# A change to a kernel

A Trainium2 kernel in Tile. Each change is traced through the code before it is run; then its result is given, and at the end why.

## The inputs

From the reference program:

~~~python
D_MODEL = 2048
BATCH = 1
SEQ = 256
DEPTH = 2
D_FF = 4 * D_MODEL
NORM_EPS = 1e-6
MLA_HEADS = 8
MLA_Q_RANK = 512
MLA_KV_RANK = 512
MLA_NOPE_DIM = 128
MLA_ROPE_DIM = 64
MLA_V_DIM = 128
ROPE_THETA = 10000.0
Q_BLOCK = 128
MOBA_HEADS = 8
MOBA_HEAD_DIM = 128
MOBA_BLOCK = 256
MOBA_TOPK = 3
MOBA_Q_CHUNK = 16
DIL_WINDOWS = (128, 512, 2048)
DIL_RATES = (1, 4, 16)
N_DIL = 3
DIL_HEADS_PER_GROUP = 4
DIL_HEAD_DIM = 128
SWA_Q_HEADS = 16
SWA_KV_HEADS = 2
SWA_HEAD_DIM = 64
SWA_WINDOW = 128
BAND = 128
EVEN_IN = MLA_Q_RANK + MLA_KV_RANK + MLA_ROPE_DIM + 3 * MOBA_HEADS * MOBA_HEAD_DIM
EVEN_OUT = MLA_HEADS * MLA_V_DIM + MOBA_HEADS * MOBA_HEAD_DIM
ODD_IN = 3 * N_DIL * DIL_HEADS_PER_GROUP * DIL_HEAD_DIM + (SWA_Q_HEADS + 2 * SWA_KV_HEADS) * SWA_HEAD_DIM
ODD_OUT = DIL_HEADS_PER_GROUP * DIL_HEAD_DIM + SWA_Q_HEADS * SWA_HEAD_DIM
kernel_name = "hybrid_mla_moba_dilated_swa_trunk"
_drawn_inputs = setup_inputs
def setup_inputs(seed: int = 0) -> dict:
    key = jax.random.key(seed)
    ks = jax.random.split(key, 15)
    n_even = (DEPTH + 1) // 2
    n_odd = DEPTH // 2
    f32 = jnp.float32
    def w(k, shape, fan_in):
        return jax.random.normal(k, shape, f32) * fan_in ** -0.5
    def gain(k, shape):
        return 1.0 + 0.05 * jax.random.normal(k, shape, f32)
    return {
        "x": jax.random.normal(ks[0], (BATCH, SEQ, D_MODEL), f32),
        "attn_norm": gain(ks[1], (DEPTH, D_MODEL)),
        "mlp_norm": gain(ks[2], (DEPTH, D_MODEL)),
        "w_up": w(ks[3], (DEPTH, D_MODEL, D_FF), D_MODEL),
        "w_down": w(ks[4], (DEPTH, D_FF, D_MODEL), D_FF),
        "ev_w_in": w(ks[5], (n_even, D_MODEL, EVEN_IN), D_MODEL),
        "ev_q_norm": gain(ks[6], (n_even, MLA_Q_RANK)),
        "ev_w_uq": w(ks[7], (n_even, MLA_Q_RANK, MLA_HEADS * (MLA_NOPE_DIM + MLA_ROPE_DIM)), MLA_Q_RANK),
        "ev_kv_norm": gain(ks[8], (n_even, MLA_KV_RANK)),
        "ev_w_ukv": w(ks[9], (n_even, MLA_KV_RANK, MLA_HEADS * (MLA_NOPE_DIM + MLA_V_DIM)), MLA_KV_RANK),
        "ev_w_out": w(ks[10], (n_even, EVEN_OUT, D_MODEL), EVEN_OUT),
        "od_w_in": w(ks[11], (n_odd, D_MODEL, ODD_IN), D_MODEL),
        "od_sinks": 0.5 * jax.random.normal(ks[12], (n_odd, SWA_Q_HEADS), f32),
        "od_w_out": w(ks[13], (n_odd, ODD_OUT, D_MODEL), ODD_OUT),
        "final_norm": gain(ks[14], (D_MODEL,)),
    }
def setup_inputs(seed=0):
    import zlib
    import numpy as np
    out = dict(_drawn_inputs(seed))
    spreads = {}
    factors = {'ev_q_norm': 8.0, 'ev_kv_norm': 5.621, 'od_sinks': 10.608}
    for name, (base, spread) in spreads.items():
        noise = np.random.default_rng([zlib.crc32(name.encode()), seed]).standard_normal(out[name].shape)
        drawn = base * np.exp(spread * noise) if base else spread * noise
        out[name] = __import__('jax').numpy.asarray(drawn.astype(out[name].dtype))
    for name, factor in factors.items():
        out[name] = (out[name] * factor).astype(out[name].dtype)
    return out
~~~

## The kernel

This version passes the check below. Parts that the changes do not touch are left out, as marked.

~~~python
import math
from contextlib import ExitStack
import numpy as np
import concourse.bass as bass
import concourse.tile as tile
from concourse import mybir
from concourse._compat import with_exitstack
F32 = mybir.dt.float32
F32R = mybir.dt.float32r
BF16 = mybir.dt.bfloat16
AF = mybir.ActivationFunctionType
OP = mybir.AluOpType
X = mybir.AxisListType.X
P = 128
T = 256
D = 2048
KT = D // P
# ... lines 18 to 20 left out
RAW_BUFS, HI_BUFS, LO_BUFS = 3, 5, 4
def slopes(n):
    return [float(2.0 ** (-8.0 * (i + 1) / n)) for i in range(n)]
class Jobs:
    def __init__(self, budget):
        self.t, self.budget = 0, budget
        self.jobs, self.done, self.owner = [], set(), {}
    def spawn(self, gen, keys=(), delay=0, pe=0.0):
        job = [gen, self.t + delay, pe, False, None]
        self.jobs.append(job)
        for k in keys:
            self.owner[k] = job
    def step(self, job):
        job[3] = True
        try:
            delay, pe, *ready = next(job[0])
            job[1], job[2], job[4] = self.t + delay, pe, ready[0] if ready else None
        except StopIteration:
            self.jobs.remove(job)
        job[3] = False
    def need(self, key):
        rounds = 0
        while key not in self.done:
            last = self.owner[key]
            for job in list(self.jobs):
                if job in self.jobs and not job[3]:
                    self.step(job)
                if key in self.done or job is last and rounds < 8:
                    break
            rounds += 1
    def tick(self):
        used = 0.0
        for job in list(self.jobs):
            while job in self.jobs and job[1] <= self.t:
                if job[4] and not job[4]():
                    break
                if job[2] and used and used + job[2] > self.budget:
                    break
                used += job[2]
                self.step(job)
        self.t += 1
    def drain(self):
        while self.jobs:
            self.step(self.jobs[0])
class Ring:
    def __init__(self, jobs, bufs):
        self.jobs, self.bufs, self.keys = jobs, bufs, []
    def full(self):
        return len(self.keys) >= self.bufs and self.keys[-self.bufs] not in self.jobs.done
    def take(self, key):
        if self.full():
            self.jobs.need(self.keys[-self.bufs])
        self.keys.append(key)
class Unit:
    def __init__(self, load):
        self.load, self.users, self.raw = load, 0, None
class Chunk:
    def __init__(self, unit, kts, views, prep=None, prods=()):
        self.unit, self.kts, self.views, self.prep, self.prods = unit, kts, views, prep, prods
        unit.users += 1
class Block:
    def __init__(self, kind, chunks, mov, done, tiles=2, take=None, extra=None):
        self.extra = extra
        self.kind, self.chunks, self.mov, self.done, self.tiles = kind, chunks, mov, done, tiles
        self.total = len(chunks) if kind == "S" else sum(len(c.kts) for c in chunks)
        self.take = take
        self.count, self.ps = 0, None
@with_exitstack
def trunk(ctx, tc, x, attn_norm, mlp_norm, w_up, w_down, ev_w_in, ev_q_norm, ev_w_uq, ev_kv_norm,
          ev_w_ukv, ev_w_out, od_w_in, od_sinks, od_w_out, final_norm, c_perm, c_rope, c_dist, out):
    nc = tc.nc
# ... lines 92 to 98 stand in the diff
    need = jobs.need
    act = nc.scalar.activation
    tt = nc.vector.tensor_tensor
    stt = nc.vector.scalar_tensor_tensor
    mm = nc.tensor.matmul
# ... lines 104 to 110 stand in the diff
        act(dst[:, :, 0:T], src, AF.Copy, scale=scale)
        tt(dst[:, :, T:], src, f32(dst[:, :, 0:T]), op=OP.subtract)
    xr = x.rearrange("b (t p) d -> p (b t) d", p=P)
    xin, early = [], []
    NG = 72
    gT = res.tile([P, NG], F32, name="gT")
    g_both = tmp.tile([P, 2, P], F32, name="t", bufs=3)
    g_first, g_rest = g_both[0:16, 0], g_both[0:56, 1]
    rows = "l (k p) -> (l k) p"
    nc.scalar.dma_start(g_first, attn_norm[0:1].rearrange(rows, p=P))
# ... lines 121 to 123 left out
    ident, perm = misc[:, 0], misc[:, 1]
    warm = tmp.tile([P, 512], BF16, name="t", bufs=3)
    nc.vector.memset(warm, 0.0)
    ones = res.tile([P, 2], F32, name="ones")
    nc.vector.memset(ones, 1.0)
    nc.vector.tensor_scalar(ident, jp, 0.0, None, op0=OP.is_equal)
    nc.gpsimd.dma_start(g_rest[0:16], attn_norm[1:2].rearrange(rows, p=P))
    nc.gpsimd.dma_start(g_rest[16:48], mlp_norm.rearrange(rows, p=P))
    nc.gpsimd.dma_start(g_rest[48:52], ev_q_norm.rearrange(rows, p=P))
    nc.gpsimd.dma_start(g_rest[52:56], ev_kv_norm.rearrange(rows, p=P))
# ... lines 134 to 141 stand in the diff
        if "warm" not in st:
            st["warm"] = banks()[:, 0]
        ps = st["warm"]
        for _ in range(n):
            mm(ps, warm[:, 0:P], warm, start=True, stop=True)
    def load_x(b):
        nc.sync.dma_start(xin[b], xr[:, :, b * T:(b + 1) * T])
    def gains(src, n, c):
        ps = side()
        nc.tensor.transpose(ps[:, 0:n], src, ident[0:n, 0:n])
# ... lines 152 to 155 left out
    xs_all = res.tile([P, KT, 2 * T], F32R, name="xs")
    def new_phase():
        st["acc"] = res.tile([P, 2, T], F32, name="acc", bufs=1)
        st["n"] = st.get("n", 0) + 1
    def make_xs(b, g0):
        xs = xs_all[:, 2 * b:2 * b + 2]
        for j in range(2):
            g = gT[:, g0 + 2 * b + j:g0 + 2 * b + j + 1]
            act(xs[:, j, 0:T], xT[b][:, j], AF.Copy, scale=g)
            stt(xs[:, j, T:], xT[b][:, j], g, f32(xs[:, j, 0:T]), op0=OP.mult, op1=OP.subtract)
        jobs.done.add(("xs", st["n"], b))
        squares(b)
    def squares(b):
        acc = st["acc"]
        if b == 0:
            act(acc, xT[b], AF.Square)
        else:
            t = temp()
            act(t, xT[b], AF.Square)
            tt(acc, acc, t, op=OP.add)
            if b == 7:
                tt(acc[:, 0], acc[:, 0], acc[:, 1], op=OP.add)
    def sum_squares(acc, ms, size):
        ps = side()
        for tok in range(2):
            mm(ps[:, tok:tok + 1], acc[:, 0, tok * P:(tok + 1) * P], ones[:, 0:1], start=True, stop=True)
        nc.vector.tensor_scalar(ms, ps[:, 0:2], 1.0 / size, EPS, op0=OP.mult, op1=OP.add)
    def broadcast(r, rB):
        ps = side()
        for tok in range(2):
            nc.tensor.transpose(ps[:, tok * P:(tok + 1) * P], r[:, tok:tok + 1].to_broadcast([P, P]), ident)
        act(rB, ps[:, 0:T], AF.Copy)
    def norm_job(n, power, fill_ms=None):
        acc = st["acc"]
# ... lines 190 to 199 left out
        st["r"] = r
        yield 1, 1
        rB = res.tile([P, T], F32, name="rB", bufs=2)
        broadcast(r, rB)
        st["rB"] = rB
        jobs.done.add(("rB", n))
    def start_norm(power, fill_ms=None):
        n = st["n"]
        jobs.spawn(norm_job(n, power, fill_ms), keys=[("rB", n)], delay=2, pe=1)
# ... lines 209 to 216 left out
        jobs.spawn(x_job(b, g0, power), keys=[("xs", st["n"], b)])
        jobs.step(jobs.owner[("xs", st["n"], b)])
    def xs_of(n):
        def mov(kt):
            need(("xs", n, kt // 2))
            return xs_all[:, kt]
        return mov
    def w_chunks(w, c0, groups, width=512):
        view = w.rearrange("(k p) c -> p k c", p=P)
        parts = [[] for _ in range(width // T)]
        for ks in groups:
            n = len(ks)
            def load(raw, a=ks[0], n=n):
                nc.sync.dma_start(raw[:, 0:n * width].rearrange("p (k c) -> p k c", c=width),
                                  view[:, a:a + n, c0:c0 + width])
            unit = Unit(load)
            for i, part in enumerate(parts):
                def views(raw, dst, n=n, i=i):
                    return [(dst[:, 0:n * T].rearrange("p (k c) -> p k c", c=T),
                             raw[:, 0:n * width].rearrange("p (k c) -> p k c", c=width)[:, :, i * T:(i + 1) * T])]
                part.append(Chunk(unit, ks, views))
        return parts
    def fours(n):
        return [list(range(k, k + 4)) for k in range(0, n, 4)]
# ... lines 241 to 243 left out
    def evac(ps, dst, scale=None, rB=None):
# ... lines 245 to 253 left out
    def scores(pairs, dist, cs, u):
        for h in range(2):
            ps = side()
            n = len(pairs[h])
            for i, (q, k) in enumerate(pairs[h]):
                mm(ps[:, 0:P], q[:, 0:P], k[:, 0:P], start=(i == 0), stop=(i == n - 1))
            for i, (q, k) in enumerate(pairs[h]):
                mm(ps[:, P:3 * P], q[:, P:T], k, start=(i == 0), stop=(i == n - 1))
            stt(u[:, h], dist, cs[h], ps[:, 0:3 * P], op0=OP.mult, op1=OP.add)
# ... lines 263 to 269 left out
    def normalise(u, rl):
        for h in range(2):
            nc.vector.tensor_scalar(u[:, h, 0:P], u[:, h, 0:P], rl[:, 0, h:h + 1], None, op0=OP.mult)
            nc.vector.tensor_scalar(u[:, h, P:], u[:, h, P:], rl[:, 1, h:h + 1], None, op0=OP.mult)
    def transpose_p(u):
        for h in range(2):
            ps = side()
            for i in range(3):
                nc.tensor.transpose(ps[:, i * P:(i + 1) * P], u[:, h, i * P:(i + 1) * P], ident)
            act(u[:, h], ps[:, 0:3 * P], AF.Copy)
    def att_job(pool, ring, pairs, dist, cs, v, dst, key, sink=None, wait=None):
        while ring.full():
            yield 1, 2, lambda: not ring.full()
        ring.take(key)
# ... lines 284 to 289 left out
        if sink is not None:
            nsk = sink.unsqueeze(1).to_broadcast([P, 2, 2])
            tt(nm, nm, nsk, op=OP.min)
            e = pool.tile([P, 2, 2], F32, name="e", bufs=4)
            tt(e, nm, nsk, op=OP.subtract)
# ... lines 295 to 299 left out
        if sink is not None:
            tt(l, l, e, op=OP.add)
# ... lines 302 to 312 left out
        if late:
            yield 1, 1
        dst = dst()
        ps = side()
        n = dst.shape[1]
        for h in range(2):
            o = ps[:, (h % n) * T:(h % n + 1) * T]
            mm(o, v[0](h, 0), u[:, h, 0:T], start=(n == 2 or h == 0), stop=False)
            mm(o[:, P:T], v[0](h, 1), u[:, h, T:3 * P], start=False, stop=(n == 2 or h == 1))
        split_into(dst, ps[:, 0:n * T].rearrange("p (n t) -> p n t", t=T))
# ... lines 323 to 329 stand in the diff
    def consume(block, i, hi, lo):
        if block.kind == "S":
            return consume_products(block, i, hi, lo)
        if block.ps is None:
            block.ps = (block.take or banks)()
        ps, tiles, kts = block.ps, block.tiles, block.chunks[i].kts
        hi = hi[:, 0:len(kts) * tiles * P].rearrange("p (k c) -> p k c", c=tiles * P)
        lo = lo[:, 0:len(kts) * tiles * P].rearrange("p (k c) -> p k c", c=tiles * P)
        if block.kind == "N":
            order = [(n, tok) for n in range(len(kts)) for tok in range(2)]
        elif block.kind == "last" and block.count + len(kts) == block.total:
            order = [(n, j) for j in range(tiles) for n in range(len(kts))]
        else:
            order = [(n, j) for n in range(len(kts)) for j in range(tiles)]
        if block.extra and block.count + len(kts) == block.total:
            block.extra(ps)
        for n, j in order:
            m = block.mov(kts[n])
            first, last = block.count + n == 0, block.count + n == block.total - 1
            if block.kind == "N":
                o = ps[:, j, 0:T]
                xh, xl = m[:, j * P:(j + 1) * P], m[:, T + j * P:T + (j + 1) * P]
                mm(o, xh, hi[:, n], start=first, stop=False)
                mm(o, xh, lo[:, n], start=False, stop=False)
                mm(o, xl, hi[:, n], start=False, stop=last)
# ... lines 355 to 363 stand in the diff
                mm(ps[j], lo[:, n, c], m[:, 0:T], start=False, stop=last)
            else:
                if not last:
                    mm(ps[:, j], hi[:, n, c], m, start=first, stop=False)
                mm(ps[:, j, 0:T], lo[:, n, c], m[:, 0:T], start=False, stop=False)
                if last:
                    mm(ps[:, j], hi[:, n, c], m, start=False, stop=True)
        block.count += len(kts)
        if block.count == block.total:
            block.done(ps)
    def consume_products(block, i, hi, lo):
# ... lines 375 to 394 stand in the diff
        if block.count == block.total:
            block.done("s1", block.ps["s1"])
    def even_mixer():
        g_attn, g_mlp = 0, 32
        pool_ctx = ExitStack()
        E = {}
        phase = {}
        def open_pool():
            open_banks(pool_ctx, "even_ps")
            pool = E["pool"] = pool_ctx.enter_context(tc.tile_pool(name="even", bufs=1, reuse_waits="tile"))
            early.extend(pool.tile([P, 512], F32, name="mla", bufs=rings["mla"].bufs) for _ in range(2))
# ... lines 406 to 418 left out
        def qkv(key, name="qkv"):
            rings[name].take(key)
            return E["pool"].tile([P, 2, T], F32, name=name, bufs=rings[name].bufs)
        n0 = 1
        mov = xs_of(n0)
        def lat_done(name, b, g0):
            def done(ps):
                lat = E[name, b] = qkv(name)
                evac(ps, lat)
                if b == 1:
                    jobs.spawn(lat_job(name, g0), keys=[name], delay=2)
            return done
        def lat_job(name, g0):
            pool = E["pool"]
            while not jobs.done >= ({("rB", n0)} if name == "latq" else {("rB", n0), "latq sums"}):
                yield 1, 0
            acc = E["pool"].tile([P, 2, T], F32, name="lacc", bufs=1)
            for b in range(2):
                lat = E[name, b]
                tt(lat, lat, st["rB"][:, None, :].to_broadcast([P, 2, T]), op=OP.mult)
                if b == 0:
                    act(acc, lat, AF.Square)
                else:
                    t = temp()
                    act(t, lat, AF.Square)
                    tt(acc, acc, t, op=OP.add)
                    tt(acc[:, 0], acc[:, 0], acc[:, 1], op=OP.add)
# ... lines 446 to 449 left out
            jobs.done.add(name + " sums")
# ... lines 451 to 453 left out
            rB = tmp.tile([P, T], F32, name="lrB", bufs=1)
            broadcast(r, rB)
            for b in range(2):
                lat = E[name, b]
                for j in range(2):
                    stt(lat[:, j], lat[:, j], gT[:, g0 + 2 * b + j:g0 + 2 * b + j + 1], rB,
                        op0=OP.mult, op1=OP.mult)
# ... lines 461 to 469 left out
        first = [[0], [1], [2, 3], [4, 5], [6, 7]] + fours(KT)[2:]
# ... lines 471 to 476 left out
        def kpe_views(a):
            def views(raw, dst):
                dv = dst.rearrange("p (k d c) -> p k d c", d=2, c=64)
                rv = raw[:, a * 64:(a + 8) * 64].rearrange("p (k c) -> p k c", c=64)
                return [(dv[:, :, d], rv) for d in range(2)]
# ... lines 482 to 493 left out
        def kpe_done(ps):
# ... lines 495 to 500 left out
            def job():
                rotate(kp, 1, [(slice(0, 64), E["kA"][0:64].unsqueeze(1)),
                               (slice(64, 128), E["kB"][64:128].unsqueeze(1))])
                jobs.done.add("kpe")
                yield 1, 0
            jobs.spawn(job(), keys=["kpe"], delay=2, pe=1)
        unit = Unit(kpe_load)
        add(Block("T", [Chunk(unit, list(range(a, a + 8)), kpe_views(a)) for a in (0, 8)], mov, kpe_done, tiles=1))
# ... lines 509 to 511 left out
        def dst(i):
# ... lines 513 to 517 left out
        def moba(pr):
            S = {"v": []}
# ... lines 520 to 523 left out
            def dk(ps):
                q, k = S["q"], qkv(("scores", key))
                evac(ps, k, rB=st["rB"])
                jobs.spawn(att_job(E["pool"], rings["u"], [[(q[:, h], k[:, h])] for h in range(2)], E["dist"][:, 0],
                                   [-sl8[2 * pr + h] for h in range(2)], S["v"], lambda: dst(4 + pr), key, wait="mla done" if pr >= 2 else None),
                           keys=[key, ("scores", key)], delay=2, pe=2)
# ... lines 530 to 538 left out
        def cut(view, pr, width, a, b):
            def views(raw, dst):
                rv = raw[:, 0:8 * width].rearrange("p (k h c) -> p k h c", h=2, c=width)
                return [(dst[:, 0:8 * (b - a)].rearrange("p (k h c) -> p k h c", h=2, c=b - a), rv[:, :, :, a:b])]
            return views
        def mla(pr):
            S = {"v": []}
# ... lines 546 to 551 left out
            def d_rope(ps):
# ... lines 553 to 556 left out
                def job():
                    rotate(qp, 1, [(slice(0, P), qp)])
                    jobs.done.add(("qp", pr))
                    yield 1, 0
# ... lines 561 to 564 left out
            def dk(ps):
                q, k = S["q"], qkv(("scores", key), "mla")
                evac(ps, k)
                def job():
                    def ready():
                        return jobs.done >= {"kpe", ("qp", pr)}
                    while not ready():
                        yield 1, 2, ready
                    qp = S["qp"][:, 0]
                    yield from att_job(E["pool"], rings["u"], [[(q[:, 0], k[:, 0]), (qp, E["kA"])],
                                                               [(q[:, 1], k[:, 1]), (qp, E["kB"])]], E["dist"][:, 1],
                                       [-1.0, -1.0], S["v"], lambda: dst(pr), key)
                    if pr == 3:
                        jobs.done.add("mla done")
# ... lines 579 to 584 left out
            return [Block("T", [Chunk(u_q, kl, cut(uq, pr, 192, 128, 192))], lat_mov("latq"), d_rope, tiles=1),
                    Block("T", [Chunk(u_q, kl, cut(uq, pr, 192, 0, 128))], lat_mov("latq"), dq),
                    Block("T", [Chunk(u_kv, kl, cut(ukv, pr, 256, 0, 128))], lat_mov("latkv"), dk),
                    Block("N", [Chunk(u_kv, kl, cut(ukv, pr, 256, 128, 256))], lat_mov("latkv"), dv)]
        for half in range(2):
# ... lines 590 to 610 left out
    def odd_mixer():
        g_mlp = 48
        n0 = 3
        pool_ctx = ExitStack()
        E = {}
        mov = xs_of(n0)
        ring_u = Ring(jobs, 2)
        def open_pool():
            open_banks(pool_ctx, "odd_ps")
            pool = E["pool"] = pool_ctx.enter_context(tc.tile_pool(name="odd", bufs=1, reuse_waits="tile"))
# ... lines 621 to 634 left out
        def kv_done(ps):
# ... lines 636 to 638 left out
            def job():
                nc.vector.tensor_copy(E["kA"][0:64], kv[0:64, 0])
                nc.vector.tensor_copy(E["kB"][64:128], kv[64:128, 0])
                s = side()
                for tok in range(2):
                    nc.tensor.transpose(s[:, tok * P:(tok + 1) * P], kv[:, 1, tok * P:(tok + 1) * P], ident)
                sv = s[:, 0:T].rearrange("p (t c) -> p t c", c=P)
                act(E["vA"][:, :, 0:64], sv[:, :, 0:64], AF.Copy)
                act(E["vB"][:, :, 64:128], sv[:, :, 64:128], AF.Copy)
                jobs.done.add("skv")
                yield 1, 0
# ... lines 650 to 652 left out
        def swa(ii):
            view = od_w_in.rearrange("(k p) c -> p k c", p=P)
            chunks = [[], []]
            for ks in fours(KT):
# ... lines 657 to 661 left out
                unit = Unit(load)
                for h in range(2):
                    def views(raw, dst, h=h):
                        rv = raw.rearrange("p (k v h g c) -> p k v h g c", k=4, v=2, h=2, g=2)
                        dv = dst.rearrange("p (k g v c) -> p k g v c", k=4, g=2, v=2)
                        return [(dv[:, :, g], rv[:, :, :, h, g]) for g in range(2)]
                    chunks[h].append(Chunk(unit, ks, views))
            def done(h):
                def f(ps):
# ... lines 671 to 674 left out
                    for hh in range(2):
# ... lines 676 to 678 left out
                        jobs.spawn(att_job(E["pool"], ring_u, [[(q[:, hh], E["kA"])], [(q[:, hh], E["kB"])]],
# ... lines 680 to 682 left out
                                   keys=[("od", j)], delay=2, pe=2)
# ... lines 684 to 689 left out
        def dil(sp):
            S = {}
# ... lines 692 to 737 left out
            def dv(g):
                def done(ps):
                    v = S["v", g] = tile_("qd", [P, 2, T], 6)
                    for tok in range(2):
                        act(v[:, tok], ps[:, tok, 0:T], AF.Copy, scale=st["r"][:, tok:tok + 1])
                    if g == 2:
                        jobs.spawn(pv_job(), keys=[("oc", sp)], delay=1, pe=2)
                return done
            def pv_job():
                need(("dp", sp))
                ps = side()
                o = ps.rearrange("p (h t) -> p h t", t=T)
                for h in range(2):
                    for g in range(3):
                        v, u = S["v", g], S["u", g]
                        mm(o[:, h], v[:, 0, h * P:(h + 1) * P], u[:, h, 0:T], start=(g == 0), stop=False)
                        mm(o[:, h, P:T], v[:, 1, h * P:(h + 1) * P], u[:, h, T:3 * P], start=False, stop=(g == 2))
# ... lines 755 to 760 left out
        for g, i in [(g, i) for g in range(3) for i in range(2)] + [(g, 2) for g in range(3)]:
            c = w_chunks(od_w_in, 1536 * i + 512 * g, fours(KT))
            pair(Block(A[i][0], c[0], mov, A[i][1](g)), Block(B[i][0], c[1], mov, B[i][1](g)))
        def o_chunks(c0):
            parts = w_chunks(od_w_out, c0, [list(range(4))])
            extra = [[], []]
            for a in (0, 4):
                def load(raw, a=a):
                    rv = raw.rearrange("p (k c) -> p k c", c=512)
# ... lines 770 to 773 left out
                unit = Unit(load)
                for i in range(2):
                    extra[i].append(Chunk(unit, [4 + a + k for k in range(4)], parts[i][0].views))
            return [e + p for e, p in zip(extra, parts)]
# ... lines 778 to 780 left out
                return oC[kt // 2][:, kt % 2]
            need(("od", kt - 4))
            return oD[kt - 4][:, 0]
        out_proj(o_chunks, o_mov, g_mlp)
        return open_pool, pool_ctx.close
    def mlp(layer, last):
        n0 = 2 + 2 * layer
        mov = xs_of(n0)
        g_next = 16
        pool_ctx = ExitStack()
# ... lines 791 to 796 stand in the diff
            for i in range(2):
                c = slice(i * D // 2, (i + 1) * D // 2)
# ... lines 799 to 817 stand in the diff
                    h = E["pool"].tile([P, 7, 2 * P], F32R, name="hs", bufs=2 * nb)
# ... lines 819 to 824 stand in the diff
                        tt(r[:, 5], r[:, 4], r[:, 1], op=OP.subtract)
                        tt(r[:, 7], r[:, 3], r[:, 5], op=OP.subtract)
                        act(h[:, :, 0:P], r[:, 1:8], AF.Copy)
                        tt(h[:, :, P:], r[:, 1:8], f32(h[:, :, 0:P]), op=OP.subtract)
# ... lines 829 to 835 stand in the diff
            chunks = []
            for a in range(0, W // P, 4):
                def load(raw, a=a):
                    nc.sync.dma_start(raw.rearrange("p (k c) -> p k c", c=512), view[:, a:a + 4, c0:c0 + 512])
                unit = Unit(load)
# ... lines 841 to 888 stand in the diff
            g = hs["sum", cb] = E["pool"].tile([P, 2, 2, T], F32, name="sum", bufs=2)
            for tok, half, src in ((0, 0, p4), (0, 1, p7), (1, 0, p2), (1, 1, p3)):
                nc.gpsimd.dma_start(g[:, tok, half], src)
            jobs.done.add(("sum", cb))
        def add_sums(b):
            def f(ps):
                need(("sum", b // 2))
                g = hs["sum", b // 2]
                for j in range(2):
                    o = ps[j] if isinstance(ps, list) else ps[:, j]
                    for tok in range(2):
                        mm(o[:, tok * P:(tok + 1) * P], g[:, tok, b % 2, j * P:(j + 1) * P], ident,
                           start=False, stop=False)
            return f
        def down_done(b):
            def f(ps):
# ... lines 905 to 911 stand in the diff
                else:
                    x_done(b, g_next, 2)
            return f
        def eights(w, c0, n):
            view = w.rearrange("(k p) c -> p k c", p=P)
            chunks = []
            for a in range(0, n, 8):
                def load(raw, a=a):
                    nc.sync.dma_start(raw.rearrange("p (k c) -> p k c", c=T), view[:, a:a + 8, c0:c0 + T])
                unit = Unit(load)
                for h in range(2):
                    def views(raw, dst, h=h):
                        return [(dst, raw[:, h * 1024:(h + 1) * 1024])]
# ... lines 925 to 933 stand in the diff
                return hs[grp, pr]
            blocks = [Block("S", product_chunks(down[grp * W:(grp + 1) * W], cb * 512), mov, products_done(grp, cb))
                      for cb in range(4)]
            return [(block, i) for block in blocks for i in range(len(block.chunks))]
        stream.extend(up_list(0))
        for grp in range(NGRP - 1):
            s, u = product_list(grp), up_list(grp + 1)
            for i in range(len(u)):
                stream.extend(s[2 * i:2 * i + 2] + u[i:i + 1])
        def h_mov(kt):
            need(("h", layer, NGRP - 1, kt // 2))
            return hs[NGRP - 1, kt // 2][:, kt % 2]
        wd = down[FF - W:]
        for b in range(8):
            if last and b == 7:
                add(Block("last", eights(wd, b * T, W // P), h_mov, lambda ps: last_block(E, ps), take=take_last,
                          extra=add_sums(b)))
            else:
                add(Block("U", eights(wd, b * T, W // P), h_mov, down_done(b), take=take_up, extra=add_sums(b)))
        return open_pool, pool_ctx.close
    def final_block(E, b):
        if b == 0:
            new_phase()
            st["o"] = res.tile([P, 2, D], F32, name="xs")
        def job():
            yield 2, 1
            squares(b)
            if b == 6:
                acc = st["acc"]
                tt(acc[:, 0], acc[:, 0], acc[:, 1], op=OP.add)
            ps = side()
            pv = ps.rearrange("p (t c) -> p t c", c=T)
            for tok in range(2):
                for j in range(2):
                    nc.tensor.transpose(pv[:, tok, j * P:(j + 1) * P], xT[b][:, j, tok * P:(tok + 1) * P], ident)
            fn = E["fn"](b * T, T)
            tt(st["o"][:, :, b * T:(b + 1) * T], pv, fn[:, None, :].to_broadcast([P, 2, T]), op=OP.mult)
        jobs.spawn(job())
        jobs.step(jobs.jobs[-1])
    def last_block(E, ps):
        jobs.drain()
        o, acc, xl = st["o"], st["acc"], xT[7]
        t, sq = temp(), temp()
        for j in range(2):
# ... lines 978 to 984 stand in the diff
        def turn_out(j):
            for tok in range(2):
                nc.tensor.transpose(turn[:, j * T + tok * P:j * T + (tok + 1) * P], xl[:, j, tok * P:(tok + 1) * P], ident)
            c0 = 7 * T + j * P
            tt(o[:, :, c0:c0 + P], turn[:, j * T:(j + 1) * T].rearrange("p (t c) -> p t c", c=P),
               E["fn"](c0, P)[:, None].to_broadcast([P, 2, P]), op=OP.mult)
        add_up(acc[:, 0], True, False)
        turn_out(0)
        add_up(sq[:, 0], False, False)
        add_up(sq[:, 1], False, True)
        ms = tmp.tile([P, 2], F32, name="ms", bufs=2)
        nc.vector.tensor_scalar(ms, sums[:, :, 0], 1.0 / D, EPS, op0=OP.mult, op1=OP.add)
# ... lines 997 to 1000 left out
        W = D // 4
        for q in range(4):
            c = slice(q * W, (q + 1) * W)
            nc.vector.tensor_scalar(o[:, 0, c], o[:, 0, c], r[:, 0:1], None, op0=OP.mult)
            act(o[:, 1, c], o[:, 1, c], AF.Copy, scale=r[:, 1:2])
# ... lines 1006 to 1008 left out
    for f in (even_mixer, lambda: mlp(0, False), odd_mixer, lambda: mlp(1, True)):
        a = len(stream)
        phases.append((a,) + tuple(f()))
    starts = {p[0]: i for i, p in enumerate(phases)}
    total = len(stream)
    his, los = {}, {}
    units = []
    for block, c in stream:
        if block.chunks[c].unit not in units[-2:]:
            units.append(block.chunks[c].unit)
    at = {"load": 0, "free": 0, "hi": 0, "lo": 0}
    def load_to(n):
        while at["load"] < min(n, len(units)):
            unit = units[at["load"]]
            n = at["load"]
            unit.raw = early[n] if n < len(early) else wts.tile([P, 2048], F32, name="raw", bufs=RAW_BUFS)
            unit.load(unit.raw)
            at["load"] += 1
    def views(i, dst):
        block, c = stream[i]
        chunk = block.chunks[c]
        return chunk.views(chunk.unit.raw, dst)
    def hi_to(n):
        while at["hi"] < min(n, total):
            i = at["hi"]
            his[i] = wts.tile([P, 1024], F32R, name="hi", bufs=HI_BUFS)
            prep = stream[i][0].chunks[stream[i][1]].prep
            if prep:
                prep()
            for d, r in views(i, his[i]):
                act(d, r, AF.Copy)
            at["hi"] += 1
    def lo_to(n):
        while at["lo"] < min(n, total):
            i = at["lo"]
            los[i] = wts.tile([P, 1024], F32R, name="lo", bufs=LO_BUFS)
            for (d, r), (h, _) in zip(views(i, los[i]), views(i, his[i])):
                tt(d, r, f32(h), op=OP.subtract)
            at["lo"] += 1
            unit = stream[i][0].chunks[stream[i][1]].unit
            unit.users -= 1
            if unit.users == 0:
                at["free"] += 1
                load_to(max(at["free"], len(early)) + RAW_BUFS)
# ... lines 1053 to 1055 left out
    def chunk(i):
        block, c = stream[i]
# ... lines 1058 to 1072 left out
        act(h, x_k, AF.Copy, scale=g)
# ... lines 1074 to 1115 left out
    for i in range(START):
        chunk(i)
        blocks = beside.get(i, [])
# ... lines 1119 to 1127 left out
    jobs.spawn(x_sums(), keys=["sums"], delay=3)
# ... lines 1129 to 1135 left out
        block, c = stream[i]
# ... lines 1137 to 1143 left out
def _constants():
    perm = np.eye(P, dtype=np.float32)[np.arange(P) ^ 32]
    half = 32
# ... lines 1147 to 1157 left out
def kernel(**inputs):
# ... lines 1159 to 1163 left out
    for name in _INS + list(consts):
# ... lines 1165 to 1168 left out
        args.append(nc.dram_tensor(name, a.shape, mybir.dt.from_np(a.dtype), kind="ExternalInput").ap())
# ... lines 1170 to 1174 left out
~~~

## The check

Each version is built for the chip and then run in the instruction-level simulator with its race detector on. The run must end, and the outputs must be finite and agree with the reference within bounds. A version can fail by a data race, a semaphore race, a deadlock, NaN or inf, wrong values, a read of memory that it has not written, or a refusal by the build. The simulator fills memory that was never written with NaN and refuses most reads of bytes that still belong to an earlier tile. Tile gives a tile its slot at its first write; tiles of one tag take their slots in the order in which the code first writes them, while other ready work may be reordered; a deadlock over slots is found when the kernel is built.

## Change 1, to the kernel above

~~~diff
--- before.py
+++ after.py
@@ -92,7 +92,6 @@
     wts = ctx.enter_context(tc.tile_pool(name="wts", bufs=1))
     res = ctx.enter_context(tc.tile_pool(name="res", bufs=1))
     tmp = ctx.enter_context(tc.tile_pool(name="tmp", bufs=1))
-    psum = ctx.enter_context(tc.tile_pool(name="psum", bufs=1, space=bass.MemoryType.PSUM))
     dram = ctx.enter_context(tc.tile_pool(name="dram", bufs=1, space=bass.MemoryType.DRAM))
     ctx.enter_context(tc.manual_schedule())
     jobs = Jobs(2)
@@ -104,7 +103,7 @@
     def f32(ap):
         return ap.bitcast(F32)
     def side():
-        return psum.tile([P, 512], F32, name="side", bufs=2)
+        return st["side"]()
     def temp():
         return tmp.tile([P, 2, T], F32, name="t", bufs=3)
     def split_into(dst, src, scale=1.0):
@@ -134,8 +133,9 @@
     nc.gpsimd.dma_start(perm, c_perm)
     st = {}
     def open_banks(pool_ctx, name):
-        st["banks"] = pool_ctx.enter_context(
+        pool = st["banks"] = pool_ctx.enter_context(
             tc.tile_pool(name=name, bufs=1, space=bass.MemoryType.PSUM, reuse_waits="tile"))
+        st["side"] = lambda: pool.tile([P, 512], F32, name="side", bufs=2)
     def banks(name="mm", bufs=3):
         return st["banks"].tile([P, 2, 512], F32, name=name, bufs=bufs)
     def keep_warm(n):
@@ -323,7 +323,7 @@
         jobs.done.add(key)
     stream = []
     X11, X22, X12, S1, S2, S3, S4 = range(7)
-    HOME = {1: ("s0", 0), 2: ("s0", 1), 3: ("s0", 2), 5: ("s1", 0), 7: ("s1", 1), 6: ("s1", 2), 4: ("s1", 3)}
+    HOME = {1: ("s0", 0), 2: ("s0", 1), 3: ("s0", 2), 8: ("s0", 3), 5: ("s1", 0), 7: ("s1", 1), 6: ("s1", 2), 4: ("s1", 3)}
     def add(block):
         for i in range(len(block.chunks)):
             stream.append((block, i))
@@ -355,9 +355,10 @@
                 continue
             c = slice(j * P, (j + 1) * P)
             if block.kind == "U":
-                mm(ps[:, j], hi[:, n, c], m[:, 0:T], start=first and j == 0, stop=False)
-                mm(ps[:, j], hi[:, n, c], m[:, T:], start=False, stop=False)
-                mm(ps[:, j], lo[:, n, c], m[:, 0:T], start=False, stop=last and j == 1)
+                o = ps[:, j, 0:T]
+                mm(o, hi[:, n, c], m[:, 0:T], start=first, stop=False)
+                mm(o, hi[:, n, c], m[:, T:], start=False, stop=False)
+                mm(o, lo[:, n, c], m[:, 0:T], start=False, stop=last)
             elif block.kind == "last":
                 mm(ps[j], hi[:, n, c], m[:, 0:T], start=first, stop=False)
                 mm(ps[j], hi[:, n, c], m[:, T:], start=False, stop=False)
@@ -375,20 +376,17 @@
         chunk = block.chunks[i]
         if block.ps is None:
             block.ps = {}
-        n = len(chunk.prods)
-        hi = hi[:, 0:n * 2 * T].rearrange("p (o q c) -> p o q c", q=2, c=T)
-        lo = lo[:, 0:n * 2 * T].rearrange("p (o q c) -> p o q c", q=2, c=T)
-        for o, (a, prod) in enumerate(chunk.prods):
+        for o, (m, a, pr, prod) in enumerate(chunk.prods):
             half, at = HOME[prod]
             if half not in block.ps:
                 block.ps[half] = banks(half, 1)
             ps = block.ps[half].rearrange("p b c -> p (b c)")[:, at * T:(at + 1) * T]
-            for q, pr in enumerate(chunk.kts):
-                x = block.mov(pr)
-                first, last = block.count < 4 and q == 0, block.count >= block.total - 4 and q == 1
-                mm(ps, x[:, a, 0:P], hi[:, o, q], start=first and at % 2 == 0, stop=False)
-                mm(ps, x[:, a, 0:P], lo[:, o, q], start=False, stop=False)
-                mm(ps, x[:, a, P:], hi[:, o, q], start=False, stop=last and (at % 2 == 1 or prod == 3))
+            bank = [(c, n) for c, ch in enumerate(block.chunks) for n, pd in enumerate(ch.prods)
+                    if HOME[pd[3]][0] == half and HOME[pd[3]][1] // 2 == at // 2]
+            x, w = block.mov(pr), slice(m * T, (m + 1) * T)
+            mm(ps, x[:, a, 0:P], hi[:, w], start=(i, o) == bank[0], stop=False)
+            mm(ps, x[:, a, 0:P], lo[:, w], start=False, stop=False)
+            mm(ps, x[:, a, P:], hi[:, w], start=False, stop=(i, o) == bank[-1])
         block.count += 1
         if block.count == block.total - 2:
             block.done("s0", block.ps["s0"])
@@ -791,6 +789,11 @@
         E = {}
         def open_pool():
             open_banks(pool_ctx, f"mlp{layer}_ps")
+            turn = [0]
+            def free_half():
+                turn[0] ^= 1
+                return banks(f"s{turn[0]}", 1)[:, 0]
+            st["side"] = free_half
             E["pool"] = pool_ctx.enter_context(tc.tile_pool(name=f"mlp{layer}", bufs=1, reuse_waits="tile"))
         def load_gain():
             fn = [E["pool"].tile([P, D // 2], F32, name=n) for n in ("w13", "w24")]
@@ -799,19 +802,23 @@
                 nc.gpsimd.dma_start(fn[i], final_norm[c].unsqueeze(0).to_broadcast([P, D // 2]))
             E["fn"] = lambda c0, n: fn[c0 // (D // 2)][:, c0 % (D // 2):c0 % (D // 2) + n]
         NGRP = 8
+        PLAIN = (3,)
         W = FF // NGRP
         nb = W // T
         up, down = w_up[layer], w_down[layer]
-        sums = [dram.tile([P, 7 * T], F32, name=f"sums{layer}_{cb}") for cb in range(4)]
+        sums = [dram.tile([P, 8 * T], F32, name=f"sums{layer}_{cb}") for cb in range(4)]
         hs = {}
         def take_up():
-            return st["banks"].tile([P, 2, T], F32, name="up", bufs=2)
+            return banks("up", 2)
         def take_last():
-            return [banks(f"s{j}", 1)[:, 0, 0:T] for j in range(2)]
+            ps = banks("up", 2)
+            return [ps[:, j, 0:T] for j in range(2)]
         def up_done(grp, b):
             def f(ps):
                 t = temp()
-                act(t, ps, AF.Relu)
+                act(t, ps[:, :, T:], AF.Copy)
+                tt(t, ps[:, :, 0:T], t, op=OP.add)
+                act(t, t, AF.Relu)
                 r = E["pool"].tile([P, 8, P], F32, name="hr", bufs=1)
                 act(r[:, 0:4].rearrange("p (j k) t -> p j (k t)", j=2), t, AF.Square)
                 def job():
@@ -819,6 +826,9 @@
                     if grp == NGRP - 1:
                         h = h.rearrange("p o t -> p (o t)")[:, 0:4 * T].rearrange("p (j t) -> p j t", j=2)
                         split_into(h, r[:, 0:4].rearrange("p (j k) t -> p j (k t)", j=2))
+                    elif b in PLAIN:
+                        act(h[:, 0:4, 0:P], r[:, 0:4], AF.Copy)
+                        tt(h[:, 0:4, P:], r[:, 0:4], f32(h[:, 0:4, 0:P]), op=OP.subtract)
                     else:
                         tt(r[:, 4], r[:, 0], r[:, 2], op=OP.add)
                         tt(r[:, 6], r[:, 1], r[:, 0], op=OP.subtract)
@@ -829,7 +839,7 @@
                     hs[grp, b] = h
                     jobs.done.add(("h", layer, grp, b))
                     yield 1, 0
-                jobs.spawn(job(), keys=[("h", layer, grp, b)], delay=1)
+                jobs.spawn(job(), keys=[("h", layer, grp, b)], delay=b % 2)
             return f
         def product_chunks(wd, c0):
             view = wd.rearrange("(k p) c -> p k c", p=P)
@@ -841,48 +851,75 @@
                 made = {}
                 def blocks(raw):
                     return raw.rearrange("p (q k h c) -> p q k h c", q=2, k=2, c=T)
-                def four(t):
-                    return t.rearrange("p (o q c) -> p o q c", o=2, q=2)
-                def prep13(unit=unit, made=made):
+                def prep13(unit=unit, made=made, nq=sum(a // 2 + q not in PLAIN for q in range(2))):
                     w = blocks(unit.raw)
-                    t = made[13] = E["pool"].tile([P, 1024], F32, name="w13")
-                    tt(four(t), w[:, :, :, 1].rearrange("p q k c -> p k q c"),
-                       w[:, :, 0].rearrange("p q h c -> p h q c"), op=OP.subtract)
-                def prep24(unit=unit, made=made):
+                    t = made[13] = E["pool"].tile([P, 1024], F32, name="w13")[:, 0:2 * nq * T]
+                    tt(t.rearrange("p (o q c) -> p o q c", o=2, q=nq), w[:, 0:nq, :, 1].rearrange("p q k c -> p k q c"),
+                       w[:, 0:nq, 0].rearrange("p q h c -> p h q c"), op=OP.subtract)
+                def prep24(unit=unit, made=made, nq=sum(a // 2 + q not in PLAIN for q in range(2))):
                     w = blocks(unit.raw)
-                    t = made[24] = E["pool"].tile([P, 1024], F32, name="w24")
-                    tt(four(t)[:, 0], four(made[13])[:, 1], w[:, :, 0, 0], op=OP.add)
-                    tt(four(t)[:, 1], w[:, :, 1, 0], four(t)[:, 0], op=OP.subtract)
-                def plain(raw, dst):
-                    return [(four(dst), blocks(raw)[:, :, :, 0].rearrange("p q k c -> p k q c"))]
-                def single(raw, dst):
-                    return [(dst[:, 0:512].rearrange("p (q c) -> p q c", q=2), blocks(raw)[:, :, 1, 1])]
-                def of(name, made=made):
-                    return lambda raw, dst: [(dst, made[name])]
-                ks = [a // 2, a // 2 + 1]
-                chunks += [Chunk(unit, ks, plain, prods=((X11, 1), (X12, 2))),
-                           Chunk(unit, ks, single, prods=((S4, 3),)),
-                           Chunk(unit, ks, of(13), prep13, ((S1, 5), (S3, 7))),
-                           Chunk(unit, ks, of(24), prep24, ((S2, 6), (X22, 4)))]
+                    t = made[24] = E["pool"].tile([P, 1024], F32, name="w24")[:, 0:2 * nq * T]
+                    t2, t4 = (t.rearrange("p (o q c) -> p o q c", o=2, q=nq)[:, i] for i in range(2))
+                    t3 = made[13].rearrange("p (o q c) -> p o q c", o=2, q=nq)[:, 1]
+                    tt(t2, t3, w[:, 0:nq, 0, 0], op=OP.add)
+                    tt(t4, w[:, 0:nq, 1, 0], t2, op=OP.subtract)
+                def views_of(*parts, made=made):
+                    def views(raw, dst):
+                        at, out = 0, []
+                        for n, src in parts:
+                            out.append((dst[:, at * T:(at + n) * T].rearrange("p (o c) -> p o c", c=T), src(blocks(raw))))
+                            at += n
+                        return out
+                    return views
+                def column(w):
+                    return w[:, :, :, 0].rearrange("p q k c -> p (q k) c")
+                prs = [a // 2, a // 2 + 1]
+                prod = [q for q in range(2) if prs[q] not in PLAIN]
+                plain = [q for q in range(2) if prs[q] in PLAIN]
+                nq = len(prod)
+                one, two, three, four_ = [], [], [], []
+                for q in range(2):
+                    if q in prod:
+                        one += [(2 * q, X11, prs[q], 1), (2 * q + 1, X12, prs[q], 2)]
+                    else:
+                        one += [(2 * q, 1, prs[q], 2), (2 * q + 1, 3, prs[q], 2),
+                                (2 * q, 0, prs[q], 4), (2 * q + 1, 2, prs[q], 4)]
+                rest = [(nq, lambda w, nq=nq: w[:, 0:nq, 1, 1])] if nq else []
+                two += [(i, S4, prs[q], 3) for i, q in enumerate(prod)]
+                for i, q in enumerate(plain):
+                    m = nq + 2 * i
+                    rest.append((2, lambda w, q=q: w[:, q, :, 1]))
+                    two += [(m, 1, prs[q], 3), (m + 1, 3, prs[q], 3), (m, 0, prs[q], 8), (m + 1, 2, prs[q], 8)]
+                chunks += [Chunk(unit, prs, views_of((4, column)), prods=one),
+                           Chunk(unit, prs, views_of(*rest), prods=two)]
+                if nq:
+                    def made_views(name, made=made, nq=nq):
+                        return lambda raw, dst: [(dst[:, 0:2 * nq * T], made[name])]
+                    for i, q in enumerate(prod):
+                        three += [(i, S1, prs[q], 5), (nq + i, S3, prs[q], 7)]
+                        four_ += [(i, S2, prs[q], 6), (nq + i, X22, prs[q], 4)]
+                    chunks += [Chunk(unit, prs, made_views(13), prep13, three),
+                               Chunk(unit, prs, made_views(24), prep24, four_)]
             return chunks
         def products_done(grp, cb):
             def f(half, ps):
-                n = 3 if half == "s0" else 4
-                stage = E["pool"].tile([P, 4 * T], F32, name="stage", bufs=2)[:, 0:n * T]
-                act(stage, ps.rearrange("p b c -> p (b c)")[:, 0:n * T], AF.Copy)
-                to = sums[cb][:, 0:n * T] if half == "s0" else sums[cb][:, 3 * T:]
+                stage = E["pool"].tile([P, 4 * T], F32, name="stage", bufs=2)
+                act(stage, ps.rearrange("p b c -> p (b c)"), AF.Copy)
+                to = sums[cb][:, 0:4 * T] if half == "s0" else sums[cb][:, 4 * T:]
                 if grp == 0:
                     nc.gpsimd.dma_start(to, stage)
                 else:
                     nc.gpsimd.dma_start(to, stage, accum_op=OP.add)
                 if grp == NGRP - 2 and half == "s1":
                     jobs.spawn(combine(cb), keys=[("sum", cb)], delay=2)
-                    if last and cb == 3:
-                        load_gain()
+                    if cb == 3:
+                        st["side"] = lambda: banks("s0", 1)[:, 0]
+                        if last:
+                            load_gain()
             return f
         def combine(cb):
-            p1, p2, p3, p5, p7, p6, p4 = (sums[cb][:, i * T:(i + 1) * T] for i in range(7))
-            for step in (((p2, p1), (p6, p1)), ((p7, p6),), ((p6, p5), (p4, p7)), ((p3, p6), (p7, p5))):
+            p1, p2, p3, p8, p5, p7, p6, p4 = (sums[cb][:, i * T:(i + 1) * T] for i in range(8))
+            for step in (((p2, p1), (p6, p1)), ((p7, p6),), ((p6, p5), (p4, p7), (p8, p5)), ((p3, p6), (p7, p8))):
                 for to, src in step:
                     nc.gpsimd.dma_start(to, src, accum_op=OP.add)
                 yield 2, 0
@@ -905,7 +942,7 @@
                 need(("rB", n0))
                 t = temp()
                 rB = E.setdefault("rB", st["rB"])
-                tt(t, ps, rB[:, None, :].to_broadcast([P, 2, T]), op=OP.mult)
+                tt(t, ps[:, :, 0:T], rB[:, None, :].to_broadcast([P, 2, T]), op=OP.mult)
                 tt(xT[b], xT[b], t, op=OP.add)
                 if last:
                     final_block(E, b)
@@ -925,9 +962,12 @@
                     chunks.append(Chunk(unit, list(range(a + 4 * h, a + 4 * h + 4)), views))
             return chunks
         def up_list(grp):
-            blocks = [Block("U", eights(up, grp * W + b * T, KT), mov, up_done(grp, b), take=take_up)
-                      for b in range(nb)]
-            return [(block, i) for block in blocks for i in range(len(block.chunks))]
+            order = []
+            for b in range(0, nb, 2):
+                c = w_chunks(up, grp * W + b * T, fours(KT))
+                two = [Block("T", c[i], mov, up_done(grp, b + i), take=take_up) for i in range(2)]
+                order += [(block, i) for i in range(len(c[0])) for block in two]
+            return order
         def product_list(grp):
             def mov(pr):
                 need(("h", layer, grp, pr))
@@ -978,7 +1018,7 @@
             tt(t[:, j], ps[j], E["rB"], op=OP.mult)
             tt(xl[:, j], xl[:, j], t[:, j], op=OP.add)
             act(sq[:, j], xl[:, j], AF.Square)
-        sums, turn = banks("s0", 1), side()
+        sums, turn = banks("s1", 1), side()
         def add_up(a, first, last):
             for tok in range(2):
                 mm(sums[:, tok, 0:1], a[:, tok * P:(tok + 1) * P], ones[:, 0:1], start=first, stop=last)
~~~

### Trace

1. The hunks in order.
 - The outer `psum` pool (tag `side`, 2 banks) goes. `side()` becomes `st["side"]()`.
 - `open_banks` now sets `st["side"]` to allocate tag `side`, bufs 2, in the phase's PSUM pool.
 - `HOME` gains product 8 at ("s0", 3).
 - Kind "U" writes `ps[:, j, 0:T]` with its own start per j.
 - `consume_products` takes tuples (m, a, pr, prod) and computes start/stop per bank.
 - The mlp pool sets `st["side"] = free_half`, which alternates tags s1 and s0.
 - `PLAIN = (3,)`; `sums` widens to 8T; tag `up` becomes [P,2,512] bufs 2; `take_last` uses `up`.
 - `up_done` adds two column halves, and plain blocks store four slices of h; the job delay becomes `b % 2`.
 - `product_chunks`, `products_done` and `combine` are rewritten for eight products.
 - `down_done` reads `ps[:, :, 0:T]`; `up_list` uses kind "T" in interleaved pairs; `last_block` takes `sums` from s1.

2. PSUM space. Even: `mm` 3 × 2 banks plus `side` 2 is 8. MLP: s0 2, s1 2, `up` 2 × [P,2,512] F32 = 4, so 8, with no `side` tag there because `free_half` replaces the lambda right after `open_banks`. The Trainium skill gives 8 banks of 2 KiB per partition on its PSUM page. The odd phase had 2 outer banks plus its own; the same two are now inside. It fits exactly.

3. Is `side()` called before any `open_banks`? `keep_warm` already needs `st["banks"]` through `banks()`, as does the first chunk. The first call of `gains` and the first open are in left-out lines; nothing printed shows the wrong order.

4. Can `side()` in an MLP collide with an open product tile? Tags s0 and s1 have bufs 1. A side tile first written while a product block holds the slot would make PE wait for an evacuation that follows in PE's own order, a deadlock. The callers: `norm_job` started at the end of the mixer's output projection (delay 2, pe 1, one printed `yield 1, 1`), `final_block`, and `last_block`. `up_list(0)` gives 4 blocks × 4 chunks = 16 chunks before the first product chunk, and s1 is taken only at product chunk 2. The norm's input, all eight xs, is demanded by up chunk 6. Its two side uses fall inside those 16 ticks unless the left-out yields are long. Attention jobs are forced by `need` in the output projection. `final_block` runs after `st["side"] = lambda: banks("s0", 1)[:, 0]`, set at the last s1 evacuation, when no product remains. In layer 0 the next norm starts at the end of the down blocks, so it gets s0 or the odd pool's `side`. On the printed lines no overlap appears.

5. Product arithmetic. nb = 4, W//P = 8, so a is 0 and 4, prs [0,1] and [2,3]; total 8 chunks. For a=4: prod=[0], plain=[1], nq=1.
 - `one`: (0,X11,2,1), (1,X12,2,2), (2,1,3,2), (3,3,3,2), (2,0,3,4), (3,2,3,4). `column` flattens (q k), so m=2,3 are q=1, k=0,1, column half 0.
 - Plain h is r[0:4] with index 2j+k: slices 1,3 are token half 1, slices 0,2 token half 0. Product 2 thus gets (tok 1, half 0), product 4 (tok 0, half 0).
 - `two`: (0,S4,2,3), (1,1,3,3), (2,3,3,3), (1,0,3,8), (2,2,3,8), with `rest` placing w[q,:,1] at blocks 1 and 2. Product 3 gets (1,1), product 8 (0,1).
 The gather reads p4, p7, p2, p3 into exactly those places.

6. `combine`: p2=P1+P2; p6=P1+P6; p7=P7+P6+P1; p6 then adds P5; p4 adds p7; p8=P8+P5; p3 adds p6; p7 adds p8. Result p7 = P7+P6+P1+P5+P8, and P8 enters no other output. The old sum for p7 was the same without P8. The unpack order 1,2,3,8,5,7,6,4 equals the HOME slot order, with s0 stored at 0:4T and s1 at 4T:8T. Each (grp, cb) writes product 8, so no slot is evacuated unwritten.

7. Accumulation flags. Bank of slot `at` is at//2. For s0 bank 1 (products 3, 8): list (1,0),(1,1) from a=0, then chunk 5's five entries; start only at (1,0). The PSUM page says a first_mm matmul clears the bits of the whole bank, and later unflagged matmuls overwrite where clear; so product 8's first write overwrites, and the rest add. For s1 bank 1 (6, 4): start at chunk 3's first entry, product 6; product 4 follows, then chunk 4 adds to it. Stop falls on the last entry in order. No second start occurs in an open bank.

8. Is s0 evacuated too early? `done("s0")` fires at count 6, after chunks 0..5; chunks 6 and 7 hold products 5, 7, 6, 4 only. All of s0 is finished.

9. Views: for nq=1, `made[13]` is [P,512] viewed o=2, q=1; t3 is its second half; `hi[:, 0:512]` is filled and m reaches 0 and 1. `rest` for a=4 fills 3 blocks, m up to 2. The unread tail of hi and lo is never touched. The default `nq` in the preps is evaluated per loop turn.

10. Kind "T" for up: `w_chunks` gives kts 4 and width 256 per part, `mm(ps[:, j], hi, m)` 512 columns, one bank per j. Columns 0:T hold hi·xh + lo·xh, T: hold hi·xl; `up_done` copies the second to SBUF on ScalarE, then VectorE adds with one PSUM input, which is legal.

11. Tag `hr` has bufs 1. Blocks 0 and 1 of a pair now end on adjacent up chunks. Does r of block 1 get written before block 0's job has read r? That would make ACT wait on a later ACT read. Block 0 is spawned with delay 0, so `job[1] <= self.t` holds at the next `tick`; its pe is 0, so the budget test cannot stop it. With one tick per up chunk, before or after the chunk, job 0 is issued before block 1's last chunk. Block 1's job has delay 1, and the next block ends 7 up chunks later. The loop's tick lines are left out; a tick per up chunk is assumed.

12. Tag `up`: pair 0 holds both slots; both evacuations are issued before pair 1's first matmul. `hs` bufs 8 covers two groups of 4. Units: up 2 chunks, products 4 with 2 per trip, so the order is S0, U0, S1, U1, and `units[-2:]` keeps each once.

13. Down: "U" starts each j in its own bank; the extra runs at the second of 2 chunks, after start. `take_last` gives halves in separate banks. `last_block` uses s1 for `sums` and s0 for `turn`, so they differ.

14. Weighing: no step followed to a failure. The riskiest new access is the bufs-1 `hr` write by block 1, closed by `delay=b % 2`; next is `free_half` sharing s0/s1, closed by the 16 up chunks before products. The residual doubt lies in the left-out norm yields and first open. The forecast is a pass.

Verdict before the run: it passes the check (chance of passing: 80 in 100).

### Result

The version passed the check.

## Why change 1 passed

A near version deadlocked:

~~~text
DeadlockException: Deadlock detected!
Tile raw_3732 (needed by I-3733, InstDMACopy from kernel.py::849) is waiting for a slot of tag 'raw' (without tag= or offset=, a tile's tag is its name) of pool 'wts' (bufs=3); all of that tag's slots are held by raw_3575, raw_3629, raw_3671.
Tile hr_3719 (needed by I-3720, InstActivation from kernel.py::823) is waiting for a slot of tag 'hr' (without tag= or offset=, a tile's tag is its name) of pool 'mlp0' (bufs=1); all of that tag's slots are held by hr_3693.
If the tiles on a line above must be live at the same time, raise bufs= for their tag or give some of them another tag.
  line 1211, in kernel: with tile.TileContext(nc) as tc:
~~~

From that version to this one:

~~~diff
--- before.py
+++ after.py
@@ -840,5 +840,5 @@
                     jobs.done.add(("h", layer, grp, b))
                     yield 1, 0
-                jobs.spawn(job(), keys=[("h", layer, grp, b)], delay=1)
+                jobs.spawn(job(), keys=[("h", layer, grp, b)], delay=b % 2)
             return f
         def product_chunks(wd, c0):
~~~

The easiest place to break was the one-slot tag `hr`: `r = E["pool"].tile([P, 8, P], F32, name="hr", bufs=1)`. The new `up_list` interleaves two "T" blocks, so in `up_list(0)` block 1 ends one stream entry after block 0. Each end issues `act(r[:, 0:4]...)`, while the reads of `r` wait in `job()`.

`delay=b % 2` gives block 0's job delay 0, so it is due at the next `tick()`; its pe of 0.0 escapes the budget test. Its reads, `act(h...)` among them, are thus issued before block 1's write. Block 1's job keeps delay 1, with the next block ending 7 up chunks later.

With `delay=1` for both, block 0's job comes due one tick too late. The message shows hr_3719, needed by InstActivation I-3720, waiting for the slot held by hr_3693. The release lies behind that activation, in code order on the same engine. The raw_3732 line is likely the same stall, seen from the weight loads.

Before the change `delay=1` was safe because the blocks ran one after another, each of 4 chunks. The deciding rule, one slot released only after its readers, comes from the message and `bufs=1`.

On a chip. No chip run of this version is shown, and a pass in the simulator leaves that open.

The trace in hindsight. The forecast was right, and step 11 decided it: it asked whether block 1's write comes before block 0's reads of `r`, and closed that with `delay=b % 2` and a pe of 0. The near version's deadlock on `hr` confirms both the risk and the line.



Steps 3 and 4 left open the first `open_banks` and the yields of `norm_job`; step 11 rested on tick lines that are left out. The pass settles these for the build and the simulator.

To carry over. Under `tc.manual_schedule()`, when blocks are interleaved so that two end on adjacent steps, check every one-slot tile that a block's end writes: if the deferred job reads it on the same engine that makes that write, or its read waits for work behind that write, the job must be issued before the next block's end writes that tag again.
